# A change to a kernel

A Trainium2 kernel in Tile for eight cores. Each change is traced through the code before it is run; then its result is given, and at the end why.

## The inputs

From the reference program:

~~~python
D_MODEL = 2048
BATCH = 1
SEQ = 256
DEPTH = 1
CHUNK = 64
EPS = 1e-6
PLE_DIM = 256
POOL_WINDOWS = (2, 4, 8, 16)
POOL_WIDTH = D_MODEL // 2
POOL_GROUP_DIM = POOL_WIDTH // len(POOL_WINDOWS)
SGU_BLOCK = 128
SGU_GROUPS = 8
SGU_WIDTH = D_MODEL // 2
SGU_GROUP_DIM = SGU_WIDTH // SGU_GROUPS
N_IN = POOL_WIDTH + 2 * SGU_WIDTH
N_EXPERT_GROUPS = 4
EXPERTS_PER_GROUP = 8
N_EXPERTS = N_EXPERT_GROUPS * EXPERTS_PER_GROUP
TOP_K_EXPERT = 2
D_EXPERT = D_MODEL // 4
MOE_BLOCK_ROWS = 256
kernel_name = "hybrid_pool_sgu_hmoe_block"
~~~

The reference program's inputs, by name, type and shape, before any split over the cores:

~~~text
x: bfloat16 [1, 256, 2048]
p: bfloat16 [1, 1, 256, 256]
g_mix: bfloat16 [1, 2048]
w_in: bfloat16 [1, 2048, 3072]
w_pool: bfloat16 [1, 4, 256, 256]
pool_scale: bfloat16 [1, 1024]
w_branch_a: bfloat16 [1, 1024, 2048]
sgu_ln_g: bfloat16 [1, 1024]
sgu_ln_b: bfloat16 [1, 1024]
w_spatial: bfloat16 [1, 8, 128, 128]
b_spatial: bfloat16 [1, 8, 128]
w_branch_b: bfloat16 [1, 1024, 2048]
w_merge_gate: bfloat16 [1, 2048, 4096]
b_merge_gate: bfloat16 [1, 4096]
w_out: bfloat16 [1, 2048, 2048]
g_ffn: bfloat16 [1, 2048]
w_router_group: bfloat16 [1, 2048, 4]
b_router_group: bfloat16 [1, 4]
w_router_expert: bfloat16 [1, 4, 2048, 8]
b_router_expert: bfloat16 [1, 4, 8]
w_exp_gate: bfloat16 [1, 32, 2048, 512]
w_exp_up: bfloat16 [1, 32, 2048, 512]
w_exp_down: bfloat16 [1, 32, 512, 2048]
g_ple: bfloat16 [1, 2048]
w_ple_gate: bfloat16 [1, 2048, 2048]
b_ple_gate: bfloat16 [1, 2048]
w_ple_up: bfloat16 [1, 256, 2048]
g_final: bfloat16 [2048]
~~~

## The kernel

This version passes the check below. Parts that the changes do not touch are left out, as marked.

~~~python
import numpy as np
import concourse.bass as bass
from concourse import mybir
from concourse.masks import make_identity
BF = mybir.dt.bfloat16
FH = mybir.dt.float16
F32 = mybir.dt.float32
U32 = mybir.dt.uint32
ACT = mybir.ActivationFunctionType
OP = mybir.AluOpType
AX = mybir.AxisListType
ALL = ("core_a", "core_b", "hbm")
GROUPS = [list(range(8))]
D = 2048
EPS = 1e-6
SQD = float(D) ** 0.5
CAP = 64
def input_shard_spec():
    return {
        "w_branch_a": (None, None, ALL),
        "w_branch_b": (None, None, ALL),
        "w_out": (None, None, ALL),
        "w_ple_gate": (None, None, ALL),
        "w_ple_up": (None, None, ALL),
        "b_ple_gate": (None, ALL),
        "g_ffn": (None, ALL),
        "g_ple": (None, ALL),
        "g_final": (ALL,),
        "sgu_ln_g": (None, ALL),
        "sgu_ln_b": (None, ALL),
        "w_spatial": (None, ALL, None, None),
        "b_spatial": (None, ALL, None),
        "w_router_group": (None, ALL, None),
        "w_router_expert": (None, None, ALL, None),
# ... lines 35 to 37 left out
    }
def _pool_tables():
    t = np.zeros((4, 256, 256), np.float32)
    for g, w in enumerate((2, 4, 8, 16)):
        for i in range(256):
            lo = max(0, i - w + 1)
            t[g, lo : i + 1, i] = 1.0 / min(i + 1, w)
            t[g, i, i] -= 1.0
    return t
def kernel(tc, ins, outs):
    nc = tc.nc
    out = outs[0]
    pid_s = nc.sync.partition_id()
    pool_tab = nc.inline_tensor(_pool_tables().reshape(4 * 256, 256).astype(np.float16), name="pool_tab")
    sel_np = np.broadcast_to(
        (np.arange(8)[:, None, None] * 4 + np.arange(4)[None, None, :]).astype(np.float32),
        (8, 128, 4),
    ).copy()
    sel_tab = nc.inline_tensor(sel_np.reshape(8 * 128, 4), name="sel_tab")
    with (
        tc.sbuf_pool(name="wp", bufs=1) as wp,
        tc.sbuf_pool(name="sb", bufs=1) as sb,
        tc.psum_pool(name="ps", bufs=8) as psp,
    ):
        def ps(name, dt=F32):
            return psp.tile([128, 512 if dt == F32 else 1024], dt, name=name, tag="ps")
        mhalf = sb.tile([128, 2], F32, name="mhalf")
        nc.vector.memset(mhalf[:], -0.5)
        def rsqrt(dst, src, eps):
            w = dst.shape[1]
            nc.vector.tensor_scalar(dst, src, eps, None, OP.add)
            nc.gpsimd.tensor_tensor(dst, dst, mhalf[:, 0:w], OP.pow)
        from concourse.mybir import DependencyClass, DependencyInfo, DependencyReason
        paced = []
        INFLIGHT = 3
        def load(dst, src, pace=True):
            d = nc.sync.dma_start(out=dst, in_=src)
            if pace:
                if len(paced) >= INFLIGHT:
                    tc.add_manual_dep(
                        d.ins,
                        paced[-INFLIGHT].ins.name,
                        DependencyInfo(DependencyClass.Sync, DependencyReason.DATA),
                        reason="bounded number of bulk loads in flight",
                    )
                paced.append(d)
            return d
        RING = 13
        def ring(name):
            return wp.tile([128, 16, 256], BF, name=name, tag="ring", bufs=RING)
        rows = lambda ap: ap.rearrange("(r p) -> r p", p=128)
        vec = sb.tile([40, 128], BF, name="vec")
        nc.vector.memset(vec[:], 0.0)
        nc.scalar.dma_start(out=vec[0:16, :], in_=rows(ins["g_mix"][0]))
        xt = sb.tile([128, 2, D], BF, name="xt", tag="act8", bufs=5)
        for i in range(2):
            load(xt[:, i, :], ins["x"][0, i * 128 : (i + 1) * 128, :])
        win = ins["w_in"][0].rearrange("(j p) n -> p j n", p=128)
        wva = ring("wva")
        wu_in = ring("wu_in")
        load(wva[:, :, 0:128], win[:, :, bass.ds(pid_s * 128 + 2048, 128)])
        load(wva[:, :, 128:256], win[:, :, bass.ds(pid_s * 128, 128)])
        load(wu_in[:, :, 0:128], win[:, :, bass.ds(pid_s * 128 + 1024, 128)])
        small = [
            (vec[16:17, :], rows(ins["sgu_ln_g"][0])),
            (vec[17:18, :], rows(ins["sgu_ln_b"][0])),
            (vec[34:35, :], ins["b_spatial"][0]),
        ]
        wsp = sb.tile([128, 128], BF, name="wsp")
        small.append((wsp[:], ins["w_spatial"][0, 0]))
        bt = sb.tile([128, 2, 256], FH, name="bt")
        small.append(
            (
                bt[:],
                pool_tab[:, :].rearrange("(g i p) n -> p g i n", g=4, p=128)[:, bass.ds(pid_s // 2, 1)].squeeze(1),
            )
        )
        small.append((vec[36:38, :], rows(ins["b_merge_gate"][0, bass.ds(pid_s * 256, 256)])))
        small.append((vec[38:40, :], rows(ins["b_merge_gate"][0, bass.ds(pid_s * 256 + 2048, 256)])))
        for a, b in small:
            load(a, b, pace=False)
        wmg_d = ins["w_merge_gate"][0].rearrange("(j p) n -> p j n", p=128)
        wmg = [ring("wmg0"), ring("wmg1")]
        for q in range(2):
            for hf in range(2):
                load(
                    wmg[q][:, hf * 8 : hf * 8 + 8, :],
                    wmg_d[:, hf * 8 : hf * 8 + 8, bass.ds(pid_s * 256 + 2048 * q, 256)],
                )
        xs = sb.tile([128, 2, 256], BF, name="xs")
        wr = sb.tile([128, 2, 36], BF, name="wr")
        pt = sb.tile([128, 2, 256], BF, name="pt", tag="t1", bufs=4)
        wpu = sb.tile([128, 2, 256], BF, name="wpu", tag="t1", bufs=4)
        perm4 = sb.tile([128, 4], F32, name="perm4")
        small = [
            (vec[18:26, :], rows(ins["pool_scale"][0])),
            (vec[26:28, :], rows(ins["g_ffn"][0])),
            (vec[28:30, :], rows(ins["g_ple"][0])),
            (vec[30:32, :], rows(ins["g_final"])),
            (vec[32:34, :], rows(ins["b_ple_gate"][0])),
            (vec[35:36, 0:4], ins["b_router_group"][:, :]),
            (vec[35:36, 4:36], ins["b_router_expert"][:, :, :].rearrange("a g e -> a (g e)")),
            (xs[:], ins["x"][0].rearrange("(i p) n -> p i n", p=128)[:, :, bass.ds(pid_s * 256, 256)]),
            (wr[:, :, 0:4], ins["w_router_group"][0].rearrange("(m p) g -> p m g", p=128)),
        ]
        for m in range(2):
            small.append(
                (
                    wr[:, m, 4:36].rearrange("p (g e) -> p g e", g=4),
                    ins["w_router_expert"][0, :, m * 128 : (m + 1) * 128, :].rearrange("g p e -> p g e"),
                )
            )
        small += [
            (pt[:], ins["p"][0, 0].rearrange("(i p) n -> p i n", p=128)),
            (wpu[:], ins["w_ple_up"][0].rearrange("(k p) n -> p k n", p=128)),
            (perm4[:], sel_tab[:, :].rearrange("(c p) n -> p c n", p=128)[:, bass.ds(pid_s, 1)].squeeze(1)),
        ]
        for a, b in small:
            load(a, b, pace=False)
        wpl = sb.tile([128, 8, 256], BF, name="wpl")
        load(wpl[:], ins["w_pool"][0].rearrange("g (i p) n -> p (g i) n", p=128))
        wab = ring("wab")
        wba, wbb = wab[:, 0:8, :], wab[:, 8:16, :]
        load(wba, ins["w_branch_a"][0].rearrange("(k p) n -> p k n", p=128))
        load(wbb, ins["w_branch_b"][0].rearrange("(k p) n -> p k n", p=128))
        wo = ring("wo")
        for hf in range(2):
            load(
                wo[:, hf * 8 : hf * 8 + 8, :],
                ins["w_out"][0].rearrange("(k p) n -> p k n", p=128)[:, hf * 8 : hf * 8 + 8, :],
            )
        wgd, wud, wdd = ins["w_exp_gate"][0], ins["w_exp_up"][0], ins["w_exp_down"][0]
        gu = [[[None] * 2 for _ in range(2)] for _ in range(4)]
        for q in range(2):
            for kh in range(2):
                for w, src in ((0, wgd), (1, wud)):
                    for e in (2 * q, 2 * q + 1):
                        t = ring(f"gu{e}{w}{kh}")[:].rearrange("p a b -> p (a b)").rearrange("p (k n) -> p k n", n=512)
                        for hf in range(2):
                            r0 = kh * 1024 + hf * 512
                            load(
                                t[:, hf * 4 : hf * 4 + 4, :],
                                src[e, r0 : r0 + 512].rearrange("(j p) n -> p j n", p=128),
                            )
                        gu[e][w][kh] = t
        wdn = []
        for n in range(4):
            pair = []
            for q in range(2):
                t = ring(f"d{n}{q}")[:].rearrange("p a b -> p (a b)").rearrange("p (h k n) -> p h k n", h=2, n=512)
                for hh in range(2):
                    load(
                        t[:, hh],
                        wdd[2 * q + hh].rearrange("(j p) n -> p j n", p=128)[:, :, n * 512 : (n + 1) * 512],
                    )
                pair.append(t)
            wdn.append(pair)
        wpg = ring("wpg")
        for hf in range(2):
            load(
                wpg[:, hf * 8 : hf * 8 + 8, :],
                ins["w_ple_gate"][0].rearrange("(k p) n -> p k n", p=128)[:, hf * 8 : hf * 8 + 8, :],
            )
        identf = sb.tile([128, 128], F32, name="identf")
        make_identity(nc, identf[:])
        ident = sb.tile([128, 128], BF, name="ident")
        nc.vector.tensor_copy(ident[:], identf[:])
        ones = sb.tile([128, 128], BF, name="ones")
        nc.vector.memset(ones[:], 1.0)
        onesf = sb.tile([128, 128], F32, name="onesf")
        nc.vector.memset(onesf[:], 1.0)
        ustr = sb.tile([128, 128], BF, name="ustr")
        nc.gpsimd.affine_select(
            out=ustr[:], in_=ones[:], compare_op=OP.is_gt, fill=0.0, base=0, pattern=[[1, 128]], channel_multiplier=-1
        )
        io64i = sb.tile([128, CAP], mybir.dt.int32, name="io64i")
        nc.gpsimd.iota(io64i[:], pattern=[[1, CAP]], base=0, channel_multiplier=0)
        io64 = sb.tile([128, CAP], F32, name="io64")
        nc.vector.tensor_copy(io64[:], io64i[:])
        iogi = sb.tile([128, 4, 8], mybir.dt.int32, name="iogi")
        nc.gpsimd.iota(iogi[:], pattern=[[1, 4], [0, 8]], base=0, channel_multiplier=0)
        iog = sb.tile([128, 32], F32, name="iog")
        nc.vector.tensor_copy(iog[:], iogi[:].rearrange("p a b -> p (a b)"))
        pgm = ps("pgm", BF)
        nc.tensor.transpose(pgm[:, 0:16], vec[0:16, :], ident[0:16, 0:16])
        gmixT = sb.tile([128, 16], F32, name="gmixT")
        nc.vector.tensor_scalar(gmixT[:], pgm[:, 0:16], SQD, None, OP.mult)
        hT = sb.tile([128, 16, 256], FH, name="hT", tag="act8", bufs=5)
        for jj in range(4):
# ... lines 227 to 233 left out
            for j4 in range(4):
                j = jj * 4 + j4
                if j4 % 2:
                    nc.scalar.activation(
                        hT[:, j, :], pT[:, j4 * 256 : j4 * 256 + 256], ACT.Copy, scale=gmixT[:, j : j + 1]
                    )
                else:
                    nc.vector.tensor_scalar(
                        hT[:, j, :], pT[:, j4 * 256 : j4 * 256 + 256], gmixT[:, j : j + 1], None, OP.mult
                    )
        ssx = sb.tile([128, 2], F32, name="ssx")
        junk = sb.tile([128, 2, D], BF, name="junk", tag="act8", bufs=5)
        nc.scalar.activation(junk[:, 0, :], xt[:, 0, :], ACT.Square, accum_out=ssx[:, 0:1])
        nc.vector.scalar_tensor_tensor(
            junk[:, 1, :], xt[:, 1, :], 1.0, xt[:, 1, :], OP.mult, OP.mult, accum_out=ssx[:, 1:2]
        )
        rsx = sb.tile([128, 2], F32, name="rsx")
        rsqrt(rsx[:], ssx[:], D * EPS)
        prx = ps("prx")
        dg = sb.tile([128, 2, 128], F32, name="dg", tag="j1", bufs=2)
        for i in range(2):
            nc.vector.tensor_scalar(dg[:, i, :], identf[:], rsx[:, i : i + 1], None, OP.mult)
            nc.tensor.matmul(prx[:, i * 128 : (i + 1) * 128], lhsT=onesf[:], rhs=dg[:, i, :], start=True, stop=True)
        rxb = sb.tile([128, 256], F32, name="rxb")
        nc.vector.tensor_copy(rxb[:], prx[:, 0:256])
        pvec = ps("pvec", BF)
        nc.tensor.transpose(pvec[:, 0:40], vec[:], ident[0:40, 0:40])
        vt = sb.tile([128, 40], F32, name="vt")
        nc.vector.tensor_copy(vt[:], pvec[:, 0:40])
        gsc = sb.tile([128, 4], F32, name="gsc")
# ... lines 264 to 268 left out
        bmgh = sb.tile([128, 4], F32, name="bmgh")
        nc.vector.tensor_scalar(bmgh[:], vt[:, 36:40], 0.5, None, OP.mult)
        def row_bcast(dst, r):
            nc.tensor.matmul(
                dst, lhsT=ident[0:40, r : r + 1].to_broadcast([40, 128]), rhs=vec[:], start=True, stop=True
            )
        nc.vector.memset(wsp[0:64, 64:128], 0.0)
        pws = ps("pws", BF)
        nc.tensor.transpose(pws[:, 0:128], wsp[:], ident[:])
        wsT = sb.tile([128, 128], BF, name="wsT")
        nc.vector.tensor_copy(wsT[:], pws[:, 0:128])
        pbb = ps("pbb")
        nc.tensor.matmul(pbb[:, 0:128], lhsT=ones[:], rhs=wsT[:], start=True, stop=True)
        row_bcast(pbb[:, 128:256], 34)
        bsb = sb.tile([128, 128], F32, name="bsb")
        nc.vector.tensor_copy(bsb[:], pbb[:, 128:256])
        BB = sb.tile([128, 128], F32, name="BB")
        nc.vector.scalar_tensor_tensor(BB[:], pbb[:, 0:128], lnbT, bsb[:], OP.mult, OP.add)
        gv = sb.tile([128, 2, 128], F32, name="gv", tag="j1", bufs=2)
        st = sb.tile([128, 2, 2], F32, name="st")
        asb = sb.tile([128, 2, 128], FH, name="asb")
        junk3 = sb.tile([128, 128], F32, name="junk3")
        for i in range(2):
            pva = ps("pva")
            for k in range(16):
                nc.tensor.matmul(
                    pva[:, 0:256], lhsT=hT[:, k, i * 128 : (i + 1) * 128], rhs=wva[:, k, :], start=(k == 0), stop=(k == 15)
                )
            nc.scalar.activation(
                gv[:, i, :], pva[:, 0:128], ACT.Gelu_apprx_tanh, scale=rsx[:, i : i + 1], accum_out=st[:, i, 0:1]
            )
            nc.vector.tensor_scalar(asb[:, i, :], pva[:, 128:256], rsx[:, i : i + 1], None, OP.mult)
            nc.vector.scalar_tensor_tensor(
                junk3[:], gv[:, i, :], 1.0, gv[:, i, :], OP.mult, OP.mult, accum_out=st[:, i, 1:2]
            )
        stA = sb.tile([128, 8, 4], F32, name="stA")
        with tc.collective(replica_groups=GROUPS, shared_outs=[stA[:]], sems=1) as cc:
            n = cc.remote_dma_broadcast_einops(
                stA[:], st[:].rearrange("p a b -> p (a b)"), remote_sem=cc.sems[0], repeat="R p f -> S p R f"
            )
            cc.wait_inc(cc.sems[0], n, acquire=[stA[:]])
        pp = ps("pp")
        for i in range(2):
            nc.tensor.matmul(pp[:, 0:256], lhsT=asb[:, i, :], rhs=bt[:, i, :], start=(i == 0), stop=(i == 1))
        poolT = sb.tile([128, 256], FH, name="poolT")
        nc.vector.tensor_copy(poolT[:], pp[:, 0:256])
        agp = sb.tile([128, 8, 256], FH, name="agp", tag="act8", bufs=5)
        with tc.collective(replica_groups=GROUPS, shared_outs=[agp[:]], sems=1) as cc:
            n = cc.remote_dma_broadcast_einops(agp[:], poolT[:], remote_sem=cc.sems[0], repeat="R p f -> S p R f")
            cc.wait_inc(cc.sems[0], n, acquire=[agp[:]])
        pu = ps("pu")
        for k in range(16):
            nc.tensor.matmul(pu[:, 0:256], lhsT=wu_in[:, k, 0:128], rhs=hT[:, k, :], start=(k == 0), stop=(k == 15))
        uT = sb.tile([128, 256], F32, name="uT")
        nc.vector.tensor_tensor(uT[:], pu[:, 0:256], rxb[:], OP.mult)
        nc.scalar.activation(uT[:], uT[:], ACT.Gelu_apprx_tanh)
        stS = sb.tile([128, 4], F32, name="stS")
        nc.vector.tensor_reduce(stS[:], stA[:].rearrange("p r f -> p f r"), AX.X, OP.add)
        mus = sb.tile([128, 2, 2], F32, name="mus")
        nc.vector.tensor_scalar(mus[:], stS[:].rearrange("p (i s) -> p i s", s=2), 1.0 / 1024, None, OP.mult)
        var = sb.tile([128, 2], F32, name="var")
# ... lines 330 to 332 left out
        rsv = sb.tile([128, 2], F32, name="rsv")
        rsqrt(rsv[:], var[:], EPS)
        vn = sb.tile([128, 2, 128], FH, name="vn")
        pvm = ps("pvm")
        for i in range(2):
            nc.vector.tensor_scalar(vn[:, i, :], gv[:, i, :], mus[:, i, 0:1], rsv[:, i : i + 1], OP.subtract, OP.mult)
            nc.tensor.matmul(pvm[:, i * 128 : (i + 1) * 128], lhsT=vn[:, i, :], rhs=wsT[:], start=True, stop=True)
        sg1 = sb.tile([128, 256], F32, name="sg1", tag="j1", bufs=2)
        sguT = sb.tile([128, 256], FH, name="sguT")
        for i in range(2):
            sl = slice(i * 128, (i + 1) * 128)
            nc.vector.scalar_tensor_tensor(sg1[:, sl], pvm[:, sl], lngT, BB[:], OP.mult, OP.add)
        nc.vector.tensor_tensor(sguT[:], sg1[:], uT[:], OP.mult)
        ags = sb.tile([128, 8, 256], FH, name="ags", tag="act8", bufs=5)
        with tc.collective(replica_groups=GROUPS, shared_outs=[ags[:]], sems=1) as cc:
            n = cc.remote_dma_broadcast_einops(ags[:], sguT[:], remote_sem=cc.sems[0], repeat="R p f -> S p R f")
            cc.wait_inc(cc.sems[0], n, acquire=[ags[:]])
        gt = sb.tile([128, 4, 256], FH, name="gt")
        for q in range(4):
            pg = ps("pg")
            for k in range(16):
                nc.tensor.matmul(
                    pg[:, 0:256],
                    lhsT=wmg[q // 2][:, k, (q % 2) * 128 : (q % 2) * 128 + 128],
                    rhs=hT[:, k, :],
                    start=(k == 0),
                    stop=(k == 15),
                )
            zg = sb.tile([128, 256], F32, name="zg", tag="j1", bufs=2)
            nc.vector.tensor_tensor(zg[:], pg[:, 0:256], rxb[:], OP.mult)
            nc.scalar.activation(gt[:, q, :], zg[:], ACT.Tanh, bias=bmgh[:, q : q + 1], scale=0.5)
        ypT = sb.tile([128, 8, 256], FH, name="ypT", tag="act8", bufs=5)
        for g in range(4):
# ... lines 366 to 379 left out
        mt = sb.tile([128, 2, 256], FH, name="mt", tag="t1", bufs=4)
        ta = sb.tile([128, 2, 256], F32, name="ta", tag="f2", bufs=3)
        tb = sb.tile([128, 2, 256], F32, name="tb", tag="f2", bufs=3)
        for (w, src, t, q0) in ((wba, ypT, ta, 0), (wbb, ags, tb, 2)):
            py = ps("py")
# ... lines 385 to 402 left out
        agm = sb.tile([128, 8, 512], FH, name="agm", tag="act8", bufs=5)
        with tc.collective(replica_groups=GROUPS, shared_outs=[agm[:]], sems=1) as cc:
            n = cc.remote_dma_broadcast_einops(
                agm[:], mt[:].rearrange("p a b -> p (a b)"), remote_sem=cc.sems[0], repeat="R p f -> S p R f"
            )
            cc.wait_inc(cc.sems[0], n, acquire=[agm[:]])
        rb = sb.tile([128, 896], F32, name="rb")
        for lo, rws in ((0, (26, 27, 30, 31)), (512, (32, 33, 35))):
# ... lines 411 to 416 left out
        gffnb, gfinb, bpleb, rbias = rb[:, 0:256], rb[:, 256:512], rb[:, 512:768], rb[:, 768:804]
        wrg = sb.tile([128, 2, 36], F32, name="wrg")
# ... lines 419 to 426 left out
        pTs = sb.tile([128, 2, 256], BF, name="pTs", tag="t1", bufs=4)
# ... lines 428 to 438 left out
        pup = sb.tile([128, 512], F32, name="pup")
# ... lines 440 to 450 left out
        x1 = sb.tile([128, 2, 256], F32, name="x1")
# ... lines 452 to 454 left out
        xg = sb.tile([128, 2, 256], BF, name="xg", tag="t1", bufs=4)
        for i in range(2):
            nc.vector.tensor_tensor(xg[:, i, :], x1[:, i, :], gffnb, OP.mult)
        lgp = sb.tile([128, 2, 37], F32, name="lgp")
        junk4 = sb.tile([128, 256], F32, name="junk4", tag="j1", bufs=2)
# ... lines 460 to 467 left out
        x1T = sb.tile([128, 512], F32, name="x1T")
# ... lines 469 to 480 left out
        agx = sb.tile([128, 8, 512], BF, name="agx", tag="act8", bufs=5)
        agl = sb.tile([128, 8, 74], F32, name="agl")
        with tc.collective(replica_groups=GROUPS, shared_outs=[agx[:], agl[:]], sems=2) as cc:
# ... lines 484 to 488 left out
            )
            cc.wait_inc(cc.sems[0], n0, acquire=[agx[:]])
            cc.wait_inc(cc.sems[1], n1, acquire=[agl[:]])
        L = sb.tile([128, 2, 37], F32, name="L")
        nc.vector.tensor_reduce(L[:].rearrange("p a b -> p (a b)"), agl[:].rearrange("p r f -> p f r"), AX.X, OP.add)
        rsh = sb.tile([128, 2], F32, name="rsh")
        rsqrt(rsh[:], L[:, :, 36], D * EPS)
        lgt = sb.tile([128, 2, 40], F32, name="lgt")
        nc.vector.memset(lgt[:], -1e30)
        gm = sb.tile([128, 2, 8], F32, name="gm")
        gi = sb.tile([128, 2, 8], U32, name="gi")
        gif = sb.tile([128, 2], F32, name="gif")
        ngm = sb.tile([128, 2], F32, name="ngm")
        gs = sb.tile([128, 2], F32, name="gs")
        pen = sb.tile([128, 2, 32], F32, name="pen")
        em = sb.tile([128, 2, 8], F32, name="em")
        ei = sb.tile([128, 2, 8], U32, name="ei")
        eif = sb.tile([128, 2, 2], F32, name="eif")
        junk5 = sb.tile([128, 4], F32, name="junk5")
# ... lines 508 to 528 left out
        m12 = sb.tile([128, 2, 2, 4], F32, name="m12")
# ... lines 530 to 532 left out
        msel = sb.tile([128, 2, 4], BF, name="msel")
# ... lines 534 to 538 left out
        pos = sb.tile([128, 2, 4], F32, name="pos")
        nc.vector.tensor_copy(pos[:].rearrange("p a b -> p (a b)"), ppos[:, 0:8])
        ed = sb.tile([128, 2], F32, name="ed")
        nc.vector.tensor_tensor(ed[:], em[:, :, 1], em[:, :, 0], OP.subtract)
        nc.scalar.activation(ed[:], ed[:], ACT.Exp)
        wts = sb.tile([128, 2, 2], F32, name="wts")
# ... lines 545 to 547 left out
        mrs = sb.tile([128, 2, 4], F32, name="mrs")
        wsel = sb.tile([128, 2, 4], F32, name="wsel")
# ... lines 550 to 555 left out
        P = sb.tile([128, 2, 4 * CAP], BF, name="P")
        W = sb.tile([128, 2, 4 * CAP], BF, name="W")
# ... lines 558 to 563 left out
        XT = sb.tile([128, 16, 256], BF, name="XT", tag="act8", bufs=5)
        for r in range(8):
            pX = ps("pX")
            for m in range(2):
                for i in range(2):
# ... lines 569 to 574 left out
                    )
            dst = XT[:, 2 * r : 2 * r + 2, :].rearrange("p a b -> p (a b)")
            if r % 2:
                nc.scalar.copy(dst, pX[:])
            else:
                nc.vector.tensor_copy(dst, pX[:])
        pS = ps("pS", BF)
        for q in range(2):
# ... lines 583 to 586 left out
        S = sb.tile([128, 2, 256], BF, name="S")
        nc.vector.tensor_copy(S[:].rearrange("p a b -> p (a b)"), pS[:, 0:512])
        hid = sb.tile([128, 2, 512], BF, name="hid")
        hidT = sb.tile([128, 2, 4, 128], BF, name="hidT")
        sil = sb.tile([128, 512], F32, name="sil", tag="f2", bufs=3)
# ... lines 592 to 610 left out
        y = sb.tile([128, 2, D], BF, name="y", tag="act8", bufs=5)
        mo = sb.tile([128, 16, 256], BF, name="mo", tag="act8", bufs=5)
        for n in range(4):
            for q in range(2):
# ... lines 615 to 624 left out
                if q:
                    nc.scalar.copy(y[:, q, n * 512 : (n + 1) * 512], pyd[:])
                else:
                    nc.vector.tensor_copy(y[:, q, n * 512 : (n + 1) * 512], pyd[:])
            for d2 in range(2):
                pm = ps("pm")
                for m in range(2):
                    dt = n * 4 + d2 * 2 + m
                    for q in range(2):
                        nc.tensor.matmul(
                            pm[:, m * 256 : (m + 1) * 256],
                            lhsT=y[:, q, dt * 128 : (dt + 1) * 128],
                            rhs=S[:, q, :],
                            start=(q == 0),
                            stop=(q == 1),
                        )
                dst = mo[:, n * 4 + d2 * 2 : n * 4 + d2 * 2 + 2, :].rearrange("p a b -> p (a b)")
                if d2:
                    nc.scalar.copy(dst, pm[:])
                else:
                    nc.vector.tensor_copy(dst, pm[:])
        a2a = sb.tile([128, 8, 512], BF, name="a2a", tag="act8", bufs=5)
        with tc.collective(replica_groups=GROUPS, shared_outs=[a2a[:]], sems=1) as cc:
            n = cc.remote_dma_broadcast_einops(
                a2a[:],
                mo[:].rearrange("p (s a) b -> p s (a b)", s=8),
                remote_sem=cc.sems[0],
                rearrange="R p S f -> S p R f",
            )
            cc.wait_inc(cc.sems[0], n, acquire=[a2a[:]])
        pacc = ps("pacc")
        for r in range(8):
            nc.tensor.matmul(pacc[:], lhsT=ident[:], rhs=a2a[:, r, :], start=(r == 0), stop=(r == 7))
        x2T = sb.tile([128, 512], F32, name="x2T")
        nc.vector.tensor_tensor(x2T[:], pacc[:], x1T[:], OP.add)
        x2g = sb.tile([128, 2, 256], BF, name="x2g", tag="t1", bufs=4)
        sq2 = sb.tile([128, 512], BF, name="sq2", tag="t1", bufs=4)
        for m in range(2):
            nc.vector.tensor_scalar(x2g[:, m, :], x2T[:, m * 256 : (m + 1) * 256], gpleT(m), None, OP.mult)
        nc.scalar.activation(sq2[:], x2T[:], ACT.Square)
        pss = ps("pss")
        for i in range(2):
# ... lines 667 to 674 left out
        ss2 = sb.tile([128, 2], F32, name="ss2")
        nc.vector.tensor_copy(ss2[:], pss[:, 0:2])
        ag2 = sb.tile([128, 8, 512], BF, name="ag2", tag="act8", bufs=5)
        ag2s = sb.tile([128, 8, 2], F32, name="ag2s")
        with tc.collective(replica_groups=GROUPS, shared_outs=[ag2[:], ag2s[:]], sems=2) as cc:
            n0 = cc.remote_dma_broadcast_einops(
                ag2[:], x2g[:].rearrange("p a b -> p (a b)"), remote_sem=cc.sems[0], repeat="R p f -> S p R f"
            )
            n1 = cc.remote_dma_broadcast_einops(
                ag2s[:], ss2[:], remote_sem=cc.sems[1], repeat="R p f -> S p R f"
            )
            cc.wait_inc(cc.sems[0], n0, acquire=[ag2[:]])
            cc.wait_inc(cc.sems[1], n1, acquire=[ag2s[:]])
        px2 = ps("px2")
        for i in range(2):
# ... lines 690 to 694 left out
                )
        x2 = sb.tile([128, 512], F32, name="x2", tag="f2", bufs=3)
        nc.vector.tensor_copy(x2[:], px2[:])
        rs2 = sb.tile([128, 2], F32, name="rs2")
        nc.vector.tensor_reduce(rs2[:], ag2s[:].rearrange("p r f -> p f r"), AX.X, OP.add)
        rsqrt(rs2[:], rs2[:], D * EPS)
        pz = ps("pz")
        for i in range(2):
            for k in range(16):
                nc.tensor.matmul(
                    pz[:, i * 256 : (i + 1) * 256],
                    lhsT=ag2[:, k // 2, (k % 2) * 256 + i * 128 : (k % 2) * 256 + i * 128 + 128],
                    rhs=wpg[:, k, :],
                    start=(k == 0),
                    stop=(k == 15),
                )
        zt = sb.tile([128, 512], F32, name="zt", tag="f2", bufs=3)
        x3 = sb.tile([128, 512], F32, name="x3", tag="f2", bufs=3)
        ss3 = sb.tile([128, 2], F32, name="ss3")
        x3g = sb.tile([128, 512], BF, name="x3g", tag="t1", bufs=4)
        junk6 = sb.tile([128, 256], F32, name="junk6", tag="j1", bufs=2)
        for i in range(2):
            sl = slice(i * 256, (i + 1) * 256)
            nc.vector.scalar_tensor_tensor(zt[:, sl], pz[:, sl], rs2[:, i : i + 1], bpleb, OP.mult, OP.add)
            nc.scalar.activation(zt[:, sl], zt[:, sl], ACT.Tanh, scale=0.5)
            nc.vector.scalar_tensor_tensor(zt[:, sl], zt[:, sl], 1.0, pup[:, sl], OP.add, OP.mult)
            nc.vector.tensor_tensor(x3[:, sl], zt[:, sl], x2[:, sl], OP.add)
            nc.scalar.activation(junk6[:], x3[:, sl], ACT.Square, accum_out=ss3[:, i : i + 1])
            nc.vector.tensor_tensor(x3g[:, sl], x3[:, sl], gfinb, OP.mult)
        ag3 = sb.tile([128, 8, 512], BF, name="ag3", tag="act8", bufs=5)
        ag3s = sb.tile([128, 8, 2], F32, name="ag3s")
        with tc.collective(replica_groups=GROUPS, shared_outs=[ag3[:], ag3s[:]], sems=2) as cc:
            n0 = cc.remote_dma_broadcast_einops(
                ag3[:], x3g[:], remote_sem=cc.sems[0], repeat="R p f -> S p R f"
            )
            n1 = cc.remote_dma_broadcast_einops(
                ag3s[:], ss3[:], remote_sem=cc.sems[1], repeat="R p f -> S p R f"
            )
            cc.wait_inc(cc.sems[0], n0, acquire=[ag3[:]])
            cc.wait_inc(cc.sems[1], n1, acquire=[ag3s[:]])
        rs3 = sb.tile([128, 2], F32, name="rs3")
        nc.vector.tensor_reduce(rs3[:], ag3s[:].rearrange("p r f -> p f r"), AX.X, OP.add)
        rsqrt(rs3[:], rs3[:], D * EPS)
        ot = sb.tile([128, 2, D], BF, name="ot", tag="act8", bufs=5)
        for i in range(2):
            src = ag3[:, :, i * 256 : (i + 1) * 256]
            dst = ot[:, i, :].rearrange("p (r n) -> p r n", r=8)
            if i:
                nc.scalar.activation(dst, src, ACT.Copy, scale=rs3[:, i : i + 1])
            else:
                nc.vector.tensor_scalar(dst, src, rs3[:, i : i + 1], None, OP.mult)
            nc.sync.dma_start(out=out[0, i * 128 : (i + 1) * 128, :], in_=ot[:, i, :])
~~~

## The check

Each version is built for the chip and then run in the instruction-level simulator with its race detector on. The run must end, and the outputs must be finite and agree with the reference within bounds. A version can fail by a data race, a semaphore race, a deadlock, NaN or inf, wrong values, a read of memory that it has not written, or a refusal by the build. The simulator fills memory that was never written with NaN and refuses most reads of bytes that still belong to an earlier tile. Tile gives a tile its slot at its first write; tiles of one tag take their slots in the order in which the code first writes them, while other ready work may be reordered; a deadlock over slots is found when the kernel is built. The race detector takes semaphore waits and drains, with what follows from them, as order. Queue order serves between TensorE's matmuls and transposes, except in the row-tile case below; on another engine it does not order a compute instruction's write after an earlier compute instruction's read, whatever the distance. It also counts as data races, when nothing orders them, two engines on one PSUM bank and 32-partition quadrant, reads included; two matmuls from different row tiles of one tiling mode into one bank and quadrant; and two Pool instructions in which different Q7 cores both read or both write the same 16 partitions, the cores being counted from each operand's start partition. A wait on an engine's compute instruction covers its earlier compute instructions. Most reads of SBUF or PSUM bytes last written under another tensor's name are refused, padding included.

## Change 1, to the kernel above

~~~diff
--- before.py
+++ after.py
@@ -57,7 +57,8 @@
     with (
         tc.sbuf_pool(name="wp", bufs=1) as wp,
         tc.sbuf_pool(name="sb", bufs=1) as sb,
-        tc.psum_pool(name="ps", bufs=8) as psp,
+        tc.psum_pool(name="ps", bufs=7) as psp,
+        tc.psum_pool(name="psw", bufs=1) as psw,
     ):
         def ps(name, dt=F32):
             return psp.tile([128, 512 if dt == F32 else 1024], dt, name=name, tag="ps")
@@ -67,6 +68,12 @@
             w = dst.shape[1]
             nc.vector.tensor_scalar(dst, src, eps, None, OP.add)
             nc.gpsimd.tensor_tensor(dst, dst, mhalf[:, 0:w], OP.pow)
+        junkw = sb.tile([128, 512], BF, name="junkw")
+        nc.gpsimd.memset(junkw[:], 0.0)
+        pwarm = psw.tile([128, 512], F32, name="pwarm")
+        def warm(n):
+            for _ in range(n):
+                nc.tensor.matmul(pwarm[:], lhsT=junkw[:, 0:128], rhs=junkw[:], start=True, stop=True)
         from concourse.mybir import DependencyClass, DependencyInfo, DependencyReason
         paced = []
         INFLIGHT = 3
@@ -98,38 +105,24 @@
         load(wva[:, :, 0:128], win[:, :, bass.ds(pid_s * 128 + 2048, 128)])
         load(wva[:, :, 128:256], win[:, :, bass.ds(pid_s * 128, 128)])
         load(wu_in[:, :, 0:128], win[:, :, bass.ds(pid_s * 128 + 1024, 128)])
-        small = [
-            (vec[16:17, :], rows(ins["sgu_ln_g"][0])),
-            (vec[17:18, :], rows(ins["sgu_ln_b"][0])),
-            (vec[34:35, :], ins["b_spatial"][0]),
-        ]
         wsp = sb.tile([128, 128], BF, name="wsp")
-        small.append((wsp[:], ins["w_spatial"][0, 0]))
         bt = sb.tile([128, 2, 256], FH, name="bt")
-        small.append(
-            (
-                bt[:],
-                pool_tab[:, :].rearrange("(g i p) n -> p g i n", g=4, p=128)[:, bass.ds(pid_s // 2, 1)].squeeze(1),
-            )
-        )
-        small.append((vec[36:38, :], rows(ins["b_merge_gate"][0, bass.ds(pid_s * 256, 256)])))
-        small.append((vec[38:40, :], rows(ins["b_merge_gate"][0, bass.ds(pid_s * 256 + 2048, 256)])))
-        for a, b in small:
-            load(a, b, pace=False)
-        wmg_d = ins["w_merge_gate"][0].rearrange("(j p) n -> p j n", p=128)
-        wmg = [ring("wmg0"), ring("wmg1")]
-        for q in range(2):
-            for hf in range(2):
-                load(
-                    wmg[q][:, hf * 8 : hf * 8 + 8, :],
-                    wmg_d[:, hf * 8 : hf * 8 + 8, bass.ds(pid_s * 256 + 2048 * q, 256)],
-                )
         xs = sb.tile([128, 2, 256], BF, name="xs")
         wr = sb.tile([128, 2, 36], BF, name="wr")
         pt = sb.tile([128, 2, 256], BF, name="pt", tag="t1", bufs=4)
         wpu = sb.tile([128, 2, 256], BF, name="wpu", tag="t1", bufs=4)
         perm4 = sb.tile([128, 4], F32, name="perm4")
         small = [
+            (vec[16:17, :], rows(ins["sgu_ln_g"][0])),
+            (vec[17:18, :], rows(ins["sgu_ln_b"][0])),
+            (vec[34:35, :], ins["b_spatial"][0]),
+            (wsp[:], ins["w_spatial"][0, 0]),
+            (
+                bt[:],
+                pool_tab[:, :].rearrange("(g i p) n -> p g i n", g=4, p=128)[:, bass.ds(pid_s // 2, 1)].squeeze(1),
+            ),
+            (vec[36:38, :], rows(ins["b_merge_gate"][0, bass.ds(pid_s * 256, 256)])),
+            (vec[38:40, :], rows(ins["b_merge_gate"][0, bass.ds(pid_s * 256 + 2048, 256)])),
             (vec[18:26, :], rows(ins["pool_scale"][0])),
             (vec[26:28, :], rows(ins["g_ffn"][0])),
             (vec[28:30, :], rows(ins["g_ple"][0])),
@@ -148,24 +141,40 @@
                 )
             )
         small += [
+            (perm4[:], sel_tab[:, :].rearrange("(c p) n -> p c n", p=128)[:, bass.ds(pid_s, 1)].squeeze(1)),
             (pt[:], ins["p"][0, 0].rearrange("(i p) n -> p i n", p=128)),
             (wpu[:], ins["w_ple_up"][0].rearrange("(k p) n -> p k n", p=128)),
-            (perm4[:], sel_tab[:, :].rearrange("(c p) n -> p c n", p=128)[:, bass.ds(pid_s, 1)].squeeze(1)),
         ]
-        for a, b in small:
-            load(a, b, pace=False)
+        def some(n):
+            for _ in range(min(n, len(small))):
+                load(*small.pop(0), pace=False)
+        some(5)
+        wmg_d = ins["w_merge_gate"][0].rearrange("(j p) n -> p j n", p=128)
+        wmg = [ring("wmg0"), ring("wmg1")]
+        for q in range(2):
+            for hf in range(2):
+                load(
+                    wmg[q][:, hf * 8 : hf * 8 + 8, :],
+                    wmg_d[:, hf * 8 : hf * 8 + 8, bass.ds(pid_s * 256 + 2048 * q, 256)],
+                )
+                some(2)
         wpl = sb.tile([128, 8, 256], BF, name="wpl")
         load(wpl[:], ins["w_pool"][0].rearrange("g (i p) n -> p (g i) n", p=128))
+        some(2)
         wab = ring("wab")
         wba, wbb = wab[:, 0:8, :], wab[:, 8:16, :]
         load(wba, ins["w_branch_a"][0].rearrange("(k p) n -> p k n", p=128))
+        some(2)
         load(wbb, ins["w_branch_b"][0].rearrange("(k p) n -> p k n", p=128))
+        some(2)
         wo = ring("wo")
         for hf in range(2):
             load(
                 wo[:, hf * 8 : hf * 8 + 8, :],
                 ins["w_out"][0].rearrange("(k p) n -> p k n", p=128)[:, hf * 8 : hf * 8 + 8, :],
             )
+            some(1)
+        some(9)
         wgd, wud, wdd = ins["w_exp_gate"][0], ins["w_exp_up"][0], ins["w_exp_down"][0]
         gu = [[[None] * 2 for _ in range(2)] for _ in range(4)]
         for q in range(2):
@@ -192,12 +201,6 @@
                     )
                 pair.append(t)
             wdn.append(pair)
-        wpg = ring("wpg")
-        for hf in range(2):
-            load(
-                wpg[:, hf * 8 : hf * 8 + 8, :],
-                ins["w_ple_gate"][0].rearrange("(k p) n -> p k n", p=128)[:, hf * 8 : hf * 8 + 8, :],
-            )
         identf = sb.tile([128, 128], F32, name="identf")
         make_identity(nc, identf[:])
         ident = sb.tile([128, 128], BF, name="ident")
@@ -249,6 +252,30 @@
         )
         rsx = sb.tile([128, 2], F32, name="rsx")
         rsqrt(rsx[:], ssx[:], D * EPS)
+        warm(10)
+        gv = sb.tile([128, 2, 128], F32, name="gv", tag="j1", bufs=2)
+        st = sb.tile([128, 2, 2], F32, name="st")
+        asb = sb.tile([128, 2, 128], FH, name="asb")
+        junk3 = sb.tile([128, 128], F32, name="junk3")
+        for i in range(2):
+            pva = ps("pva")
+            for k in range(16):
+                nc.tensor.matmul(
+                    pva[:, 0:256], lhsT=hT[:, k, i * 128 : (i + 1) * 128], rhs=wva[:, k, :], start=(k == 0), stop=(k == 15)
+                )
+            nc.scalar.activation(
+                gv[:, i, :], pva[:, 0:128], ACT.Gelu_apprx_tanh, scale=rsx[:, i : i + 1], accum_out=st[:, i, 0:1]
+            )
+            nc.vector.tensor_scalar(asb[:, i, :], pva[:, 128:256], rsx[:, i : i + 1], None, OP.mult)
+            nc.vector.scalar_tensor_tensor(
+                junk3[:], gv[:, i, :], 1.0, gv[:, i, :], OP.mult, OP.mult, accum_out=st[:, i, 1:2]
+            )
+        stA = sb.tile([128, 8, 4], F32, name="stA")
+        with tc.collective(replica_groups=GROUPS, shared_outs=[stA[:]], sems=1) as cc:
+            n = cc.remote_dma_broadcast_einops(
+                stA[:], st[:].rearrange("p a b -> p (a b)"), remote_sem=cc.sems[0], repeat="R p f -> S p R f"
+            )
+            cc.wait_inc(cc.sems[0], n, acquire=[stA[:]])
         prx = ps("prx")
         dg = sb.tile([128, 2, 128], F32, name="dg", tag="j1", bufs=2)
         for i in range(2):
@@ -284,29 +311,6 @@
         nc.vector.tensor_copy(bsb[:], pbb[:, 128:256])
         BB = sb.tile([128, 128], F32, name="BB")
         nc.vector.scalar_tensor_tensor(BB[:], pbb[:, 0:128], lnbT, bsb[:], OP.mult, OP.add)
-        gv = sb.tile([128, 2, 128], F32, name="gv", tag="j1", bufs=2)
-        st = sb.tile([128, 2, 2], F32, name="st")
-        asb = sb.tile([128, 2, 128], FH, name="asb")
-        junk3 = sb.tile([128, 128], F32, name="junk3")
-        for i in range(2):
-            pva = ps("pva")
-            for k in range(16):
-                nc.tensor.matmul(
-                    pva[:, 0:256], lhsT=hT[:, k, i * 128 : (i + 1) * 128], rhs=wva[:, k, :], start=(k == 0), stop=(k == 15)
-                )
-            nc.scalar.activation(
-                gv[:, i, :], pva[:, 0:128], ACT.Gelu_apprx_tanh, scale=rsx[:, i : i + 1], accum_out=st[:, i, 0:1]
-            )
-            nc.vector.tensor_scalar(asb[:, i, :], pva[:, 128:256], rsx[:, i : i + 1], None, OP.mult)
-            nc.vector.scalar_tensor_tensor(
-                junk3[:], gv[:, i, :], 1.0, gv[:, i, :], OP.mult, OP.mult, accum_out=st[:, i, 1:2]
-            )
-        stA = sb.tile([128, 8, 4], F32, name="stA")
-        with tc.collective(replica_groups=GROUPS, shared_outs=[stA[:]], sems=1) as cc:
-            n = cc.remote_dma_broadcast_einops(
-                stA[:], st[:].rearrange("p a b -> p (a b)"), remote_sem=cc.sems[0], repeat="R p f -> S p R f"
-            )
-            cc.wait_inc(cc.sems[0], n, acquire=[stA[:]])
         pp = ps("pp")
         for i in range(2):
             nc.tensor.matmul(pp[:, 0:256], lhsT=asb[:, i, :], rhs=bt[:, i, :], start=(i == 0), stop=(i == 1))
@@ -642,7 +646,7 @@
                 if d2:
                     nc.scalar.copy(dst, pm[:])
                 else:
-                    nc.vector.tensor_copy(dst, pm[:])
+                    last_mo = nc.vector.tensor_copy(dst, pm[:])
         a2a = sb.tile([128, 8, 512], BF, name="a2a", tag="act8", bufs=5)
         with tc.collective(replica_groups=GROUPS, shared_outs=[a2a[:]], sems=1) as cc:
             n = cc.remote_dma_broadcast_einops(
@@ -652,6 +656,19 @@
                 rearrange="R p S f -> S p R f",
             )
             cc.wait_inc(cc.sems[0], n, acquire=[a2a[:]])
+        wpg = ring("wpg")
+        for hf in range(2):
+            d = load(
+                wpg[:, hf * 8 : hf * 8 + 8, :],
+                ins["w_ple_gate"][0].rearrange("(k p) n -> p k n", p=128)[:, hf * 8 : hf * 8 + 8, :],
+            )
+            tc.add_manual_dep(
+                d.ins,
+                last_mo.ins.name,
+                DependencyInfo(DependencyClass.Sync, DependencyReason.DATA),
+                reason="the gate weights load behind the expert exchange",
+            )
+        warm(16)
         pacc = ps("pacc")
         for r in range(8):
             nc.tensor.matmul(pacc[:], lhsT=ident[:], rhs=a2a[:, r, :], start=(r == 0), stop=(r == 7))
@@ -695,52 +712,62 @@
                 )
         x2 = sb.tile([128, 512], F32, name="x2", tag="f2", bufs=3)
         nc.vector.tensor_copy(x2[:], px2[:])
+        warm(13)
         rs2 = sb.tile([128, 2], F32, name="rs2")
         nc.vector.tensor_reduce(rs2[:], ag2s[:].rearrange("p r f -> p f r"), AX.X, OP.add)
         rsqrt(rs2[:], rs2[:], D * EPS)
-        pz = ps("pz")
+        zt = sb.tile([128, 512], F32, name="zt", tag="f2", bufs=3)
+        x3 = sb.tile([128, 512], F32, name="x3", tag="f2", bufs=3)
+        x3g = sb.tile([128, 2, 129], U32, name="x3g")
+        ag3 = [sb.tile([128, 8, 129], U32, name=f"ag3{i}") for i in range(2)]
+        junk6 = sb.tile([128, 256], F32, name="junk6", tag="j1", bufs=2)
+        pz = [ps("pz0"), ps("pz1")]
         for i in range(2):
             for k in range(16):
                 nc.tensor.matmul(
-                    pz[:, i * 256 : (i + 1) * 256],
+                    pz[i][:, 0:256],
                     lhsT=ag2[:, k // 2, (k % 2) * 256 + i * 128 : (k % 2) * 256 + i * 128 + 128],
                     rhs=wpg[:, k, :],
                     start=(k == 0),
                     stop=(k == 15),
                 )
-        zt = sb.tile([128, 512], F32, name="zt", tag="f2", bufs=3)
-        x3 = sb.tile([128, 512], F32, name="x3", tag="f2", bufs=3)
-        ss3 = sb.tile([128, 2], F32, name="ss3")
-        x3g = sb.tile([128, 512], BF, name="x3g", tag="t1", bufs=4)
-        junk6 = sb.tile([128, 256], F32, name="junk6", tag="j1", bufs=2)
         for i in range(2):
             sl = slice(i * 256, (i + 1) * 256)
-            nc.vector.scalar_tensor_tensor(zt[:, sl], pz[:, sl], rs2[:, i : i + 1], bpleb, OP.mult, OP.add)
+            nc.vector.scalar_tensor_tensor(zt[:, sl], pz[i][:, 0:256], rs2[:, i : i + 1], bpleb, OP.mult, OP.add)
             nc.scalar.activation(zt[:, sl], zt[:, sl], ACT.Tanh, scale=0.5)
             nc.vector.scalar_tensor_tensor(zt[:, sl], zt[:, sl], 1.0, pup[:, sl], OP.add, OP.mult)
             nc.vector.tensor_tensor(x3[:, sl], zt[:, sl], x2[:, sl], OP.add)
-            nc.scalar.activation(junk6[:], x3[:, sl], ACT.Square, accum_out=ss3[:, i : i + 1])
-            nc.vector.tensor_tensor(x3g[:, sl], x3[:, sl], gfinb, OP.mult)
-        ag3 = sb.tile([128, 8, 512], BF, name="ag3", tag="act8", bufs=5)
-        ag3s = sb.tile([128, 8, 2], F32, name="ag3s")
-        with tc.collective(replica_groups=GROUPS, shared_outs=[ag3[:], ag3s[:]], sems=2) as cc:
-            n0 = cc.remote_dma_broadcast_einops(
-                ag3[:], x3g[:], remote_sem=cc.sems[0], repeat="R p f -> S p R f"
-            )
-            n1 = cc.remote_dma_broadcast_einops(
-                ag3s[:], ss3[:], remote_sem=cc.sems[1], repeat="R p f -> S p R f"
-            )
-            cc.wait_inc(cc.sems[0], n0, acquire=[ag3[:]])
-            cc.wait_inc(cc.sems[1], n1, acquire=[ag3s[:]])
+            nc.scalar.activation(
+                junk6[:], x3[:, sl], ACT.Square, accum_out=x3g[:, i, 128:129].bitcast(F32)
+            )
+            nc.vector.tensor_tensor(x3g[:, i, 0:128].bitcast(BF), x3[:, sl], gfinb, OP.mult)
+        with tc.collective(replica_groups=GROUPS, shared_outs=[ag3[0][:], ag3[1][:]], sems=2) as cc:
+            ns = [
+                cc.remote_dma_broadcast_einops(
+                    ag3[i][:], x3g[:, i, :], remote_sem=cc.sems[i], repeat="R p f -> S p R f"
+                )
+                for i in range(2)
+            ]
+            for i in range(2):
+                cc.wait_inc(cc.sems[i], ns[i], acquire=[ag3[i][:]])
         rs3 = sb.tile([128, 2], F32, name="rs3")
-        nc.vector.tensor_reduce(rs3[:], ag3s[:].rearrange("p r f -> p f r"), AX.X, OP.add)
-        rsqrt(rs3[:], rs3[:], D * EPS)
         ot = sb.tile([128, 2, D], BF, name="ot", tag="act8", bufs=5)
         for i in range(2):
-            src = ag3[:, :, i * 256 : (i + 1) * 256]
-            dst = ot[:, i, :].rearrange("p (r n) -> p r n", r=8)
-            if i:
-                nc.scalar.activation(dst, src, ACT.Copy, scale=rs3[:, i : i + 1])
-            else:
-                nc.vector.tensor_scalar(dst, src, rs3[:, i : i + 1], None, OP.mult)
+            nc.vector.tensor_reduce(
+                rs3[:, i : i + 1], ag3[i][:, :, 128:129].bitcast(F32).rearrange("p r f -> p f r"), AX.X, OP.add
+            )
+            rsqrt(rs3[:, i : i + 1], rs3[:, i : i + 1], D * EPS)
+            nc.vector.tensor_scalar(
+                ot[:, i, 0:1536].rearrange("p (r n) -> p r n", r=6),
+                ag3[i][:, 0:6, 0:128].bitcast(BF),
+                rs3[:, i : i + 1],
+                None,
+                OP.mult,
+            )
+            nc.scalar.activation(
+                ot[:, i, 1536:2048].rearrange("p (r n) -> p r n", r=2),
+                ag3[i][:, 6:8, 0:128].bitcast(BF),
+                ACT.Copy,
+                scale=rs3[:, i : i + 1],
+            )
             nc.sync.dma_start(out=out[0, i * 128 : (i + 1) * 128, :], in_=ot[:, i, :])
~~~

### Trace

1. Hunks in order.
 - PSUM pool `ps` goes from 8 to 7 buffers; new pool `psw` has 1.
 - New `junkw` (SBUF, BF, 512), `pwarm` (one bank) and `warm(n)`.
 - The two `small` lists merge and are issued in pieces by `some(n)`; the `wmg` loads move after the merge.
 - `wpg` leaves the preload.
 - `warm(10)`, the `gv`/`st`/`asb`/`pva` block and the `stA` collective move ahead of `prx`/`dg`.
 - `last_mo` names the even `mo` copy. `wpg` loads after the `a2a` collective with a manual dependency, then `warm(16)`.
 - Tail: `warm(13)`; `pz` becomes two banks; `x3g` becomes U32 [128,2,129] outside tag `t1`; `ag3` becomes two U32 [128,8,129] tiles outside `act8`; `ss3` and `ag3s` go; the final scaling is split between VectorE and ScalarE.

2. PSUM. The `ps` tiles are 512 F32 = 2 KiB, one bank each. 7 + 1 = 8 banks, exactly what exists. Does anything need 8 live `ps` tiles? The printed phases hold few: `pX` is evacuated on each trip, `pz0` and `pz1` are two, and `pvm`, `pu`, `pg` are one each. The expert gate/up lines (592 to 610) are left out and not guessed at. Nothing printed exceeds 7.

3. `warm`. `nc.gpsimd.memset(junkw[:], 0.0)` fills all 512 columns before any matmul reads them. GpSimd writes SBUF here, which is allowed. lhsT is [128,128], rhs is [128,512], and the output is 512 fp32 in one bank. Each matmul has start and stop, so nothing accumulates. All writers of `pwarm` are full-array TensorE matmuls and nobody reads it. No second engine touches that bank, and the zero region of `first_mm` is one bank, as the Trainium skill's PSUM page states, so neighbours keep their bits.

4. `small`. Items: 7 at the front, then `pool_scale` through `wr[:, :, 0:4]` gives 9, the `m` loop 2, and the last group 3, total 21. `some(5)` leaves 16. Four trips of `some(2)` in the `wmg` loop leave 8. After `wpl` 6, after `wba` 4, after `wbb` 2. Two `some(1)` calls leave 0, and `some(9)` runs min(9,0)=0 trips. All 21 are issued, before `make_identity` and every consumer in code order. `vec` rows 16 to 39 have the same writers as before, and the `memset` of `vec` still comes first. `pt` still precedes `wpu` in tag `t1`.

5. Ring order. wva, wu_in, wmg0, wmg1, wab, wo (6), then 16 `gu` and 8 `d` tiles make 30. `wpg` was the 31st and still is, so the 13-slot rotation is unchanged. `wpg` takes a slot whose earlier tile is one of those used by the expert matmuls or before, all ahead of it. Can the manual dependency close a cycle? `last_mo` on its last trip (n=3, d2=0) is a VectorE copy of `pm`. It needs `y`, `S` and the `d3*` weights, none of which needs `wpg`. The paced dependency on `paced[-3]` points to earlier loads. Both edges point back in code order. The first reader of `wpg` is `pz`, after both halves in code, so the dependency is traced.

6. Moved block. `pva` reads `hT` and `wva`; the activation reads `rsx`, computed by `rsqrt(rsx[:], ssx[:], ...)` just above. Nothing in the block reads `vt`, `rxb`, `wsT` or `BB`. Tag `j1`, 2 slots: the order was dg, gv, sg1; now it is gv, dg, sg1. `dg` waits for no slot. `sg1` takes dg's slot, free after the two `prx` matmuls, and gv's last reader `vn` also precedes sg1. So there is no slot cycle.
 The `stA` collective still precedes `agp` and `ags`, identically on all eight cores, and its `wait_inc` moved with its broadcast. Its source `st` is filled on both trips (columns 0 and 1 for i=0 and 1) before it.

7. Tags in the tail. `act8` loses `ag3`, so `ot` follows `ag2` with 5 slots. Tag `f2` keeps x2, zt, x3 in order. `junk6` is still the last of `j1`. Tag `t1` ends with `sq2`. The two `ag3` tiles are live together with names `ag30` and `ag31`. Would they share one single-buffer tag? The default tag is the variable's name, and here each tile receives a distinct explicit `name=`. Taken as distinct tags they hold two slots; had they shared one, the second would wait on the first inside one collective. The distinct names favour the former, and some doubt remains.

8. Space, since about 10 KiB is added. Bytes per partition, rounded to 32.
 - Tags: ring 13×8192=106496; act8 40960; t1 4096; f2 6144; j1 2048. Sum 159744.
 - mhalf through wpl: 32+256+256+1024+1024+160+32+4096=6880.
 - identf, ident, ones, onesf, ustr, io64i, io64, iogi, iog: 2560.
 - gmixT, ssx, rsx, rxb, vt, gsc, bmgh: 1376.
 - wsT, bsb, BB, st, asb, junk3, stA: 2464.
 - poolT, uT, stS, mus, var, rsv, vn, sguT, gt: 4736.
 - rb, wrg, pup, x1, lgp, x1T, agl, L: 13024.
 - rsh through junk5: 1024. m12 through wsel: 256.
 - P, W, S, hid, hidT: 7168.
 - x2T, ss2, ag2s, rs2, rs3: 2208.
 - New: junkw 1024, x3g 1032→1056, ag3 2×4128=8256. Sum 10336.
 The single tiles give 41696+10336=52032. Total 211776. The Trainium skill's SBUF page gives 224−16, about 208 KiB. About 1,200 bytes remain. It fits on the printed tiles, tightly; a few small constants would still fit.

9. Operands of the packed exchange. `x3g[:, i, 0:128].bitcast(BF)` is [128,256] and matches `x3[:, sl]` and `gfinb`. The word at 128 takes the fp32 accumulator output at byte i·516+512, a multiple of 4. i=0 covers words 0 to 128 and i=1 covers 129 to 257, so all 258 words are written under the name `x3g` before the broadcast. Neither writer touches the other's bytes: VectorE takes words 0 to 127 and ScalarE word 128.
 Receiver: `ag3[i][:, 0:6, 0:128].bitcast(BF)` is [128,6,256] with pitch 258 bf16 elements. The destination is 1536=6×256 columns. ScalarE takes ranks 6 and 7, 512 columns, 1536 to 2047. Together they cover 2048, the same rank-major order as before.
 The reduction reads [128,8,1] as [128,1,8] into [128,1], summing eight ranks as `ag3s` did per `i`.

10. `rsqrt(rs3[:, i : i + 1], ...)` has width 1, so `mhalf[:, 0:1]` fits. Both inputs of the Pool op are SBUF, with the same partitions on each core. On trip i=1 VectorE writes column 1 of `rs3` while trip 0's scaling reads column 0; the bytes are disjoint.

11. Semaphores. The last collective has `sems=2`; broadcast i increments `cc.sems[i]`, and `wait_inc(cc.sems[i], ns[i], acquire=[ag3[i][:]])` pairs count with semaphore. `x3g` is dedicated, so no later tile reuses its bytes while it is being sent.

12. `pz0` and `pz1`: the matmuls of both groups precede the readers in code, each in its own bank with its own start flag. VectorE may read `pz0` while TensorE fills `pz1`, since the banks differ; formerly they shared one. Each zt half reads `pz[i][:, 0:256]`, with the same operands as before.

13. Weighing. No certain fault was found. The remaining doubts are the SBUF total with about 1,200 bytes spare (H) and the default tag of the two `ag3` tiles (D). The riskiest new access is the packed word and bf16 payload read through bitcasts; `accum_out=x3g[:, i, 128:129].bitcast(F32)` and the per-`i` `acquire=[ag3[i][:]]` close it. The forecast is a pass.

Verdict before the run: it passes the check (chance of passing: 82 in 100).

### Result

The version passed the check.

## Why change 1 passed

A near version produced NaN or inf:

~~~text
concourse.bass_interp.WorkerFailure: Worker process crashed during simulation: 5 (exit code 1), 7 (exit code 1)
Worker 5 raised bass_rust.NonfiniteError: x3g_1216 has 2 nan elements, 0.006056201550387597%
(The other workers' errors are in this exception's `raised`, and on stderr.)
~~~

From that version to this one:

~~~diff
--- before.py
+++ after.py
@@ -719,6 +719,6 @@
         zt = sb.tile([128, 512], F32, name="zt", tag="f2", bufs=3)
         x3 = sb.tile([128, 512], F32, name="x3", tag="f2", bufs=3)
-        x3g = sb.tile([128, 2, 258], BF, name="x3g")
-        ag3 = [sb.tile([128, 8, 258], BF, name=f"ag3{i}") for i in range(2)]
+        x3g = sb.tile([128, 2, 129], U32, name="x3g")
+        ag3 = [sb.tile([128, 8, 129], U32, name=f"ag3{i}") for i in range(2)]
         junk6 = sb.tile([128, 256], F32, name="junk6", tag="j1", bufs=2)
         pz = [ps("pz0"), ps("pz1")]
@@ -739,7 +739,7 @@
             nc.vector.tensor_tensor(x3[:, sl], zt[:, sl], x2[:, sl], OP.add)
             nc.scalar.activation(
-                junk6[:], x3[:, sl], ACT.Square, accum_out=x3g[:, i, 256:258].bitcast(F32)
-            )
-            nc.vector.tensor_tensor(x3g[:, i, 0:256], x3[:, sl], gfinb, OP.mult)
+                junk6[:], x3[:, sl], ACT.Square, accum_out=x3g[:, i, 128:129].bitcast(F32)
+            )
+            nc.vector.tensor_tensor(x3g[:, i, 0:128].bitcast(BF), x3[:, sl], gfinb, OP.mult)
         with tc.collective(replica_groups=GROUPS, shared_outs=[ag3[0][:], ag3[1][:]], sems=2) as cc:
             ns = [
@@ -755,10 +755,10 @@
         for i in range(2):
             nc.vector.tensor_reduce(
-                rs3[:, i : i + 1], ag3[i][:, :, 256:258].bitcast(F32).rearrange("p r f -> p f r"), AX.X, OP.add
+                rs3[:, i : i + 1], ag3[i][:, :, 128:129].bitcast(F32).rearrange("p r f -> p f r"), AX.X, OP.add
             )
             rsqrt(rs3[:, i : i + 1], rs3[:, i : i + 1], D * EPS)
             nc.vector.tensor_scalar(
                 ot[:, i, 0:1536].rearrange("p (r n) -> p r n", r=6),
-                ag3[i][:, 0:6, 0:256],
+                ag3[i][:, 0:6, 0:128].bitcast(BF),
                 rs3[:, i : i + 1],
                 None,
@@ -767,5 +767,5 @@
             nc.scalar.activation(
                 ot[:, i, 1536:2048].rearrange("p (r n) -> p r n", r=2),
-                ag3[i][:, 6:8, 0:256],
+                ag3[i][:, 6:8, 0:128].bitcast(BF),
                 ACT.Copy,
                 scale=rs3[:, i : i + 1],
~~~

The packed exchange puts two kinds of data in one row: 256 bf16 payload values and one fp32 sum of squares. It could most easily have broken on the type under which that row is checked. The passing version declares `x3g = sb.tile([128, 2, 129], U32, name="x3g")`, so word 128 of each row is an integer word to any read that takes no bitcast, as the send of `x3g[:, i, :]` does. The fp32 meaning exists only in `accum_out=x3g[:, i, 128:129].bitcast(F32)`, and the payload only in `x3g[:, i, 0:128].bitcast(BF)`.

The near version declared `x3g` as BF [128, 2, 258] and wrote the accumulator through `x3g[:, i, 256:258].bitcast(F32)`: the same bytes. Half of a finite fp32, its low 16 bits, can have an all-ones bf16 exponent. The message fits: 2 nan elements at 0.006056201550387597% means 2 of 33024, and 128×258 = 33024, which is one `x3g[:, i, :]` slice, the source of one broadcast. The likely place is therefore the send of that slice. Only workers 5 and 7 are named, as a data-dependent bit pattern would give. The check goes by the dtype of the view through which an operand is read, which is the declared one here because the send reads `x3g[:, i, :]` without a bitcast; this comes from the simulator, not from a skill page.

On a chip. No chip run of this version is shown, and a pass in the simulator leaves that open.

The trace in hindsight. The forecast was right. Step 9 covers the deciding lines: it shows all 258 words written, at matching offsets, with payload and sum disjoint. It never asks what a finiteness check makes of fp32 bits read through a bf16 view, and U32 appears only in step 1 as a shape, so the risk that the near version met was not closed by reason.

Step 6 says "`dg` waits for no slot", and that is true: `dg` is now second in `j1` after `gv`, and the tag has 2 slots. Recounted: 21 small loads, 31 ring tiles and 8 banks hold.

Step 2 rested on the left-out expert lines and step 7 on a guess about default tags; the pass settles that the build accepts both.

To carry over. When a change packs fp32 bits and bf16 payload into one tile that is then sent, check the dtype of the view that the send reads: the simulator's finiteness check goes by that view, which has the tile's declared dtype only where it takes no bitcast, as in `x3g[:, i, :]`, and an integer view avoids false NaN.
